# A change to a kernel

A Trainium2 kernel in Tile. Each change is traced through the code before it is run; then its result is given, and at the end why.

## The inputs

From the reference program:

~~~python
D_MODEL = 1024
BATCH = 1
SEQ = 256
DEPTH = 2
GRID_W = 64
CTX_LEN = 256
HEAD_DIM = 64
ATTN_WIDTH = D_MODEL // 2
N_Q_HEADS = ATTN_WIDTH // HEAD_DIM
N_KV_HEADS = N_Q_HEADS // 4
GQA_GROUP = N_Q_HEADS // N_KV_HEADS
KV_WIDTH = N_KV_HEADS * HEAD_DIM
POOL_WINDOWS = (2, 4, 8, 16)
N_POOL_GROUPS = len(POOL_WINDOWS)
POOL_WIDTH = D_MODEL // 4
POOL_GROUP = POOL_WIDTH // N_POOL_GROUPS
N_FOURIER_GROUPS = 4
FOURIER_WIDTH = D_MODEL // 4
FOURIER_GROUP = FOURIER_WIDTH // N_FOURIER_GROUPS
MIX_WIDTH = ATTN_WIDTH + POOL_WIDTH + FOURIER_WIDTH
Q_END = ATTN_WIDTH
K_END = Q_END + KV_WIDTH
KV_END = K_END + KV_WIDTH
POOL_END = KV_END + POOL_WIDTH
IN_WIDTH = POOL_END + FOURIER_WIDTH
D_FF = -(-8 * D_MODEL // (3 * 256)) * 256
Q_BLOCK = 128
ROPE_THETA = 10000.0
EPS = 1e-6
CONV_WIDTH = 512
CONV_K = 31
N_HEADS = 8
QK_DIM = 64
V_DIM = 2 * QK_DIM
ATTN_WIDTH_2 = N_HEADS * V_DIM
QK_COLS = N_HEADS * 2 * QK_DIM
D_FF_2 = 4 * D_MODEL
ROPE_BASE = 10000.0
CONV_OFF = 0
def setup_inputs(seed=0):
    out = dict(first_inputs(seed))
    for name, value in second_inputs(seed + 1).items():
        if name != "x":
            out[name + "_2"] = value
    return out
def setup_inputs(seed=0):
    import zlib
    import numpy as np
    out = dict(_drawn_inputs(seed))
    spreads = {}
    factors = {'b_ada': 2.813,
     'g_mix': 5.12,
     'g_ffn': 3.017,
     'q_gain': 8.0,
     'k_gain': 8.0,
     'pool_scale': 7.207,
     'norm1_g_2': 8.0,
     'b_gate_2': 64.0,
     'q_norm_g_2': 28.929,
     'k_norm_g_2': 25.067,
     'lam_q_2': 3.752,
     'lam_k_2': 3.771,
     'attn_norm_g_2': 64.0,
     'b_dw_2': 64.0,
     'conv_ln_g_2': 64.0,
     'conv_ln_b_2': 64.0,
     'norm2_g_2': 6.733}
    for name, (base, spread) in spreads.items():
        noise = np.random.default_rng([zlib.crc32(name.encode()), seed]).standard_normal(out[name].shape)
        drawn = base * np.exp(spread * noise) if base else spread * noise
        out[name] = __import__('jax').numpy.asarray(drawn.astype(out[name].dtype))
    for name, factor in factors.items():
        out[name] = (out[name] * factor).astype(out[name].dtype)
    return out
~~~

## The kernel

This version passes the check below. Parts that the changes do not touch are left out, as marked.

~~~python
import math
from contextlib import ExitStack
import numpy as np
import concourse.bass as bass
import concourse.tile as tile
from concourse import mybir
from concourse.masks import make_identity
from concourse._compat import with_exitstack
F32 = mybir.dt.float32
F32R = mybir.dt.float32r
AF = mybir.ActivationFunctionType
ALU = mybir.AluOpType
AX = mybir.AxisListType
PSUM = bass.MemoryType.PSUM
P = 128
D = 1024
# ... lines 17 to 49 stand in the diff
    def sb(self, tag, w=None, dt=F32):
        pool, n = self.pools[tag]
        t = pool.tile([P, n], dt, tag=tag, name=self.nm(tag))
        return t if w is None else t[:, :w]
    def act(self, w=None, dt=F32):
        return self.sb("act", w, dt)
    def ps(self, tag):
        return self.psum[tag].tile([P, 512], F32, tag=tag, name=self.nm("p" + tag))
    def const(self, shape, s, dt=F32):
        return self.cp.tile(shape, dt, tag=s, name=s)
    def layer(self, shape, s, **k):
# ... lines 61 to 81 stand in the diff
                hi.append(h[:, i * 256 : (i + 1) * 256])
                lo.append(l[:, i * 256 : (i + 1) * 256])
# ... lines 84 to 90 stand in the diff
        n = len(hi)
# ... lines 92 to 107 stand in the diff
        nc = self.nc
        hi, lo = self.wunits(src)
        xh, xl = xs
        n = len(hi)
        for pr in pairs:
            bank = self.ps("mm")
            for jj in range(2):
                o = bank[:, jj * 256 : jj * 256 + 256]
                t = slice((2 * pr + jj) * P, (2 * pr + jj + 1) * P)
                for k in range(n):
                    nc.tensor.matmul(o, lhsT=xh[k][:, t], rhs=hi[k], start=(k == 0), stop=False)
                    nc.tensor.matmul(o, lhsT=xh[k][:, t], rhs=lo[k], start=False, stop=False)
                    nc.tensor.matmul(o, lhsT=xl[k][:, t], rhs=hi[k], start=False, stop=(k == n - 1))
            evac(pr, bank)
    def split(self, hi, lo, src):
        self.nc.scalar.copy(hi, src)
        self.nc.vector.tensor_tensor(lo, src, hi.bitcast(F32), op=ALU.subtract)
    def split_act(self, src, dst, ch, nT):
        x, l = self.act(dt=F32R), self.act(dt=F32R)
        self.split(x, l, src)
        for b in range(len(ch)):
            dst[0].append(x[:, b * nT : (b + 1) * nT])
            dst[1].append(l[:, b * nT : (b + 1) * nT])
    def rpow(self, ss, w, inv, tag):
        m = self.sb(tag, w)
        self.nc.vector.tensor_scalar(m, ss, inv, EPS, op0=ALU.mult, op1=ALU.add)
        r = self.sb(tag, w)
        self.nc.gpsimd.tensor_tensor(r, m, self.mhalf[:, :w], op=ALU.pow)
        return r
    def setup(self):
        nc = self.nc
        self.ident = self.const([P, P], "ident")
        make_identity(nc, self.ident)
# ... lines 141 to 147 left out
        self.cv = {}
    def cond(self, sfx):
        nc, a = self.nc, self.a
        stg = self.sb("tmp")
        nc.gpsimd.dma_start(stg[0:8, 0:P], a["c" + sfx].rearrange("b (k p) -> (b k) p", p=P))
        nc.gpsimd.dma_start(stg[8:16, 0:P], a["c_ctx" + sfx].rearrange("(k p) -> k p", p=P))
        ps = self.ps("ms")
        nc.tensor.transpose(ps[:, :16], stg[:16, :P], self.ident[:16, :16])
# ... lines 156 to 158 left out
        nc.scalar.activation(t, c, AF.Tanh, scale=0.5)
        u = self.sb("ti")
        nc.vector.scalar_tensor_tensor(u, t, 1.0, c, op0=ALU.add, op1=ALU.mult)
        cv = self.layer([P, KC, 32], "cv", bufs=1)
        nc.gpsimd.memset(cv, 0.0)
        nc.vector.tensor_scalar(cv[:, :, 0:2], u.rearrange("p (s k) -> p k s", s=2), 0.5, None, op0=ALU.mult)
        self.cv[sfx] = cv
    def columns(self, name, parts):
        nc = self.nc
        stg = self.sb("tmp")
        n = 0
        for ap in parts:
            nc.gpsimd.dma_start(stg[n : n + ap.shape[0], 0:P], ap)
            n += ap.shape[0]
        ps = self.ps("ms")
        nc.tensor.transpose(ps[:, :n], stg[:n, :P], self.ident[:n, :n])
# ... lines 175 to 178 left out
        return ap.rearrange("(n p) -> n p", p=P)
    def ada_begin(self, sfx, i, bcol, g1, g2, h1, h2):
        A = self.layer([P, 48, 2], "ada")
        w = self.a["w_ada" + sfx][i]
        for u in (0, 4, 1, 5, 2, 6, 3, 7) + tuple(range(8, 24)):
            v = u // 4
            post = {1: ("sc", g1), 4: ("sc", g2), 2: ("ga", h1), 5: ("ga", h2)}.get(v)
            self.queue.append((A, u, w, sfx, bcol, post))
        return A
    def ada_step(self):
# ... lines 189 to 202 stand in the diff
        for t in range(2):
            nc.tensor.transpose(ps[:, 256 + t * P : 256 + (t + 1) * P], s[:, t * P : (t + 1) * P], self.ident)
        r = self.sb("ti", 4).rearrange("p (t s) -> p t s", s=2)
        nc.vector.tensor_reduce(r, ps[:, 256:].rearrange("p (t j q) -> p t q j", t=2, j=4)[:, :, 0:2, :],
                                axis=AX.X, op=ALU.add)
        o = A[:, 2 * u : 2 * u + 2, :]
        nc.vector.tensor_tensor(o, r, bcol[:, 2 * u : 2 * u + 2].unsqueeze(2).to_broadcast([P, 2, 2]), op=ALU.add)
        if post is None:
            return
        kind, v = post
        if kind == "sc":
            c = (2 * u) % 8
            nc.vector.scalar_tensor_tensor(o, o, 1.0, v[:, c : c + 2].unsqueeze(2).to_broadcast([P, 2, 2]),
                                           op0=ALU.add, op1=ALU.mult)
        elif v != 1.0:
            nc.vector.tensor_scalar(o, o, v, None, op0=ALU.mult)
    def tick(self, n=1):
        while n and self.queue:
            self.ada_step()
            n -= 1
    def need(self, A, units):
        while self.queue and any(q[0] is A and q[1] < units for q in self.queue):
# ... lines 225 to 238 stand in the diff
    def rstd_bcast(self, sq, nt, inv):
        nc = self.nc
        ss = self.ps("S")
        for j in range(nt):
            nc.tensor.matmul(ss[:, j : j + 1], lhsT=sq[:, j * P : (j + 1) * P], rhs=self.ones[:, 0:1],
                             start=True, stop=True)
        r = self.rpow(ss[:, :nt], nt, inv, "ti")
        R = self.ps("T")[:, : nt * P]
        for j in range(nt):
            nc.tensor.matmul(R[:, j * P : (j + 1) * P], lhsT=r[:, j : j + 1].to_broadcast([P, P]), rhs=self.ident,
                             start=True, stop=True)
        return R
    def sumsq(self, tiles, n):
        nc = self.nc
        acc = None
        for k, t in enumerate(tiles):
            sq = self.sb("tmp", n)
            nc.scalar.activation(sq, t[:, :n], AF.Square)
            if acc is None:
                acc = sq
            else:
                nc.vector.tensor_tensor(acc, acc, sq, op=ALU.add)
        return acc
    def norm(self, n, A, scb, shb):
        nc = self.nc
        R = self.rstd_bcast(self.sumsq(self.xT, n), n // P, 1.0 / D)
        hh, hl = [], []
        per = 512 // n
        for k in range(KC):
            if k % per == 0:
                h, l = self.act(dt=F32R), self.act(dt=F32R)
            t = self.sb("tmp", n)
            nc.vector.tensor_tensor(t, self.xT[k][:, :n], R, op=ALU.mult)
            for s in range(n // T):
                c = slice(s * T, (s + 1) * T)
                nc.scalar.activation(t[:, c], t[:, c], AF.Identity, bias=A[:, shb + k, s : s + 1],
                                     scale=A[:, scb + k, s : s + 1])
            o = slice((k % per) * n, (k % per + 1) * n)
# ... lines 277 to 280 left out
    def residual(self, k0, ch, ps, A, gb, nT):
        for b, m in enumerate(ch):
            k = k0 + m
            for s in range(nT // T):
                c = slice(s * T, (s + 1) * T)
                self.nc.vector.scalar_tensor_tensor(self.xT[k][:, c], ps[:, b * nT + s * T : b * nT + (s + 1) * T],
                                                    A[:, gb + k, s : s + 1], self.xT[k][:, c],
                                                    op0=ALU.mult, op1=ALU.add)
# ... lines 289 to 302 left out
    def heads(self, ps, n, pr, tab, dup=1):
        nc = self.nc
        G, cs, sn, inner = tab
        w = 2 * n * 64
        out = self.sb("zo")
        z = self.sb("hd", w)
        t3 = lambda x: x.rearrange("p (t c) -> p t c", t=2)
        h3 = lambda x: x.rearrange("p (h d) -> p h d", d=64)
        h4 = lambda x: x.rearrange("p (t h d) -> p t h d", t=2, d=64)
        nc.scalar.copy(t3(z), ps)
        sq = self.sb("hd", w)
        nc.scalar.activation(sq, z, AF.Square)
        ss = self.sb("th", 2 * n)
        nc.vector.tensor_reduce(ss, h3(sq), axis=AX.X, op=ALU.add)
        r = self.rpow(ss, 2 * n, 1.0 / 64, "th")
        y = self.sb("hd", w)
        if pr == 0:
            nc.gpsimd.tensor_tensor(h4(y), h4(z), cs.unsqueeze(2).to_broadcast([P, 2, n, 64]), op=ALU.mult)
            for s in range(2):
                for o in range(32 // inner):
                    a = o * 2 * inner + s * inner
                    b = o * 2 * inner + (1 - s) * inner
                    nc.vector.tensor_tensor(h4(sq)[:, :, :, a : a + inner], h4(z)[:, :, :, b : b + inner],
                                            sn[:, :, a : a + inner].unsqueeze(2).to_broadcast([P, 2, n, inner]),
                                            op=ALU.mult)
            nc.vector.tensor_tensor(y, y, sq, op=ALU.add)
        else:
            nc.gpsimd.tensor_tensor(h3(y), h3(z), G.unsqueeze(1).to_broadcast([P, 2 * n, 64]), op=ALU.mult)
        if dup == 1:
            nc.vector.tensor_tensor(h3(out), h3(y), r.unsqueeze(2).to_broadcast([P, 2 * n, 64]), op=ALU.mult)
        else:
            nc.vector.tensor_tensor(out.rearrange("p (h u d) -> p h u d", u=dup, d=64),
                                    h3(y).unsqueeze(2).to_broadcast([P, 2 * n, dup, 64]),
                                    r.unsqueeze(2).unsqueeze(3).to_broadcast([P, 2 * n, dup, 64]), op=ALU.mult)
        return out
    def to_feat(self, zs, c):
        ps = self.ps("ms")
        n = len(zs) * T
        for j in range(2 * len(zs)):
            self.nc.tensor.transpose(ps[:, j * P : (j + 1) * P], zs[j // 2][:, (j % 2) * 256 + c * P :][:, :P], self.ident)
        t = self.act()
        self.nc.scalar.copy(t[:, :n], ps[:, :n])
        return t
    def softmax_raw(self, qT, kT, half, q0, k0):
        nc = self.nc
        nk = 512 - k0
        d = slice(half * 64, half * 64 + 64)
        S = self.ps("S")[:, :nk]
        nc.tensor.matmul(S, lhsT=qT[d, q0 : q0 + P], rhs=kT[d, k0:512], start=True, stop=True)
        mx = self.sb("ta", 1)
        nc.vector.tensor_reduce(mx, S, axis=AX.X, op=ALU.max)
        nm = self.sb("ta", 1)
        nc.vector.tensor_scalar(nm, mx, -0.125, None, op0=ALU.mult)
        p = self.sb("ap", nk)
        rs = self.sb("ta", 1)
        nc.scalar.activation(p, S, AF.Exp, bias=nm, scale=0.125, accum_out=rs)
        ri = self.sb("ta", 1)
        nc.vector.reciprocal(ri, rs)
        return p, ri
    def transpose_p(self, p):
        nk = p.shape[1]
        ps = self.ps("T")
# ... lines 365 to 370 stand in the diff
    def block1_params(self, i):
        a = self.a
        pc = self.columns("p1", [self.rows(a["b_ada"][i]), self.rows(a["g_mix"][i]), self.rows(a["g_ffn"][i]),
                                 self.rows(a["pool_scale"][i])])
        return pc, self.ada_begin("", i, pc, pc[:, 48:56], pc[:, 56:64], 1.0, 0.5)
    def block1(self, i, pc, A):
        nc, a = self.nc, self.a
        upd = i == 0
        nT = 512 if upd else T
        streams = [0, 1] if upd else [0]
        self.need(A, 8)
        tabq = self.rope_tables(self.rope1, a["q_gain"][i], 16)
        tabk = self.rope_tables(self.rope1, a["k_gain"][i], 16)
        h = self.norm(512, A, 8, 0)
        w = a["w_in"][i]
        V = self.act()
        zk = []
        def ev_kv(pr, ps):
            p3 = ps.rearrange("p (t c) -> p t c", t=2)
            nc.scalar.copy(V[:, pr * 256 : pr * 256 + 256].rearrange("p (t c) -> p t c", t=2), p3[:, :, 128:256])
# ... lines 391 to 419 stand in the diff
        wg, wd = a["w_gate_up"][i], a["w_down"][i]
        F = wg.shape[1] // 2
        f0 = 0
        for nb in (8, 8, 6):
            fa = ([], [])
            for pr in range(nb // 2):
                col = (f0 + 2 * pr) * P
                us = []
                def ev_g(ch, ps):
                    t = self.sb("tmp")
                    nc.scalar.activation(t, ps, AF.Tanh, scale=0.5)
                    nc.vector.scalar_tensor_tensor(t, t, 1.0, ps, op0=ALU.add, op1=ALU.mult)
                    us.append(t)
                def ev_u(ch, ps):
                    t = us.pop(0)
                    nc.vector.tensor_tensor(t, t, ps, op=ALU.mult)
                    self.split_act(t, fa, ch, nT)
                self.proj(wg[:, col : col + 256], f, nT, ev_g)
                self.proj(wg[:, F + col : F + col + 256], f, nT, ev_u)
            for c in range(4):
                self.proj(wd[f0 * P : (f0 + nb) * P, c * 256 : c * 256 + 256], fa, nT,
                          lambda ch, ps, c=c: self.residual(c * 2, ch, ps, A, 40, nT))
            f0 += nb
    def attend1(self, c, qT, kT, V, streams, m):
# ... lines 444 to 470 stand in the diff
        for g in range(2):
            self.nc.gpsimd.dma_start(wb[g * 64 : g * 64 + 64, g * 64 : g * 64 + 64], src[g])
        return wb
    def pool_mix(self, i, up, streams, m, scol):
        nc, a = self.nc, self.a
        n = len(streams) * T
        band = [self.act() for _ in range(4)]
        for t in range(2):
            for b in range(2):
                nc.gpsimd.dma_start(band[t * 2 + b], a["band"][t * P : (t + 1) * P, b * 512 : (b + 1) * 512])
        for c in range(2):
            ps = self.ps("ms")
            for s in streams:
                for t in range(2):
                    for g in range(2):
                        nc.tensor.matmul(ps[g * 64 : g * 64 + 64, s * T : (s + 1) * T],
                                         lhsT=up[s][:, t * 256 + c * P + g * 64 :][:, :64],
                                         rhs=band[t * 2 + c][:, g * T : (g + 1) * T], start=(t == 0), stop=(t == 1))
            d = self.sb("tmp", n)
            nc.vector.tensor_copy(d, ps[:, :n])
            wb = self.blockdiag(a["w_pool"][i][2 * c : 2 * c + 2])
            py = self.ps("ms")[:, :n]
            nc.tensor.matmul(py, lhsT=wb, rhs=d, start=True, stop=True)
            nc.scalar.activation(d, py, AF.Copy, scale=scol[:, c : c + 1])
            x, l = self.act(n, F32R), self.act(n, F32R)
            self.split(x, l, d)
            m[0][4 + c], m[1][4 + c] = x, l
    def fourier_mix(self, i, uf, streams, m):
        nc, a = self.nc, self.a
        n = len(streams) * T
        dft = [self.act() for _ in range(2)]
        for t in range(2):
            nc.gpsimd.dma_start(dft[t], a["dft"][t * P : (t + 1) * P, :])
        dc = self.sb("po")
        nc.gpsimd.dma_start(dc, a["dftc"])
        for c in range(2):
            wb = self.blockdiag(a["w_four"][i][2 * c : 2 * c + 2])
            pm = self.ps("ms")
            for r in range(2):
                nc.tensor.matmul(pm[:, r * P : (r + 1) * P], lhsT=dc[:, r * P : (r + 1) * P], rhs=wb, start=True, stop=True)
            M = self.sb("po")
            nc.vector.tensor_copy(M, pm[:, :256])
            py = self.ps("po")[:, :n]
            for s in streams:
                pq = self.ps("ms")
                for t in range(2):
                    nc.tensor.matmul(pq, lhsT=uf[s][:, t * 256 + c * P :][:, :P], rhs=dft[t], start=(t == 0), stop=(t == 1))
                q = self.sb("tmp")
# ... lines 519 to 532 left out
    def block2(self, i, pc, wd, A):
        nc, a = self.nc, self.a
        upd = i == 0
        nT = 512 if upd else T
        ns = nT // T
# ... lines 538 to 543 left out
        bg, lng, lnb, ang = hb[:, 0:16], hb[:, 16:20], hb[:, 20:24], hb[:, 24:25]
        bdw = pc[:, 80:84]
        nc.vector.tensor_scalar(wd[:, :124], wd[:, :124], 0.5, None, op0=ALU.mult)
        tabq = self.rope_tables(self.rope2, a["q_norm_g_2"][i], 32)
        tabk = self.rope_tables(self.rope2, a["k_norm_g_2"][i], 32)
        lq, lk = self.sb("po", P), self.sb("po", P)
# ... lines 550 to 556 left out
        lam = self.layer([P, 1], "lam")
        nc.vector.tensor_tensor(lam, le[:, 0:1], le[:, 1:2], op=ALU.subtract)
        nc.vector.tensor_scalar(lam, lam, lam_init, None, op0=ALU.add)
        h = self.norm(512, A, 8, 0)
        w = a["w_in_2"][i]
        zp, zc = [], [None] * 4
        def glu(cp):
            ts = []
            def ev_g(ch, ps):
                t = self.act()
                nc.scalar.activation(t, ps, AF.Tanh, scale=0.5)
                ts.append(t)
            def ev_a(ch, ps):
                z = ts.pop(0)
                nc.vector.scalar_tensor_tensor(z, z, 1.0, ps, op0=ALU.add, op1=ALU.mult)
                for b in range(len(ch)):
                    zp.append(z[:, b * nT : (b + 1) * nT])
            self.proj(w[:, 512 + cp * 256 : 512 + cp * 256 + 256], h, nT, ev_g)
            self.proj(w[:, cp * 256 : cp * 256 + 256], h, nT, ev_a)
        def tap(c, t):
            if zc[c] is None:
                zc[c] = self.act(nT)
            av = zc[c].rearrange("p (s q) -> p s q", q=T)
            zv = zp[c].rearrange("p (s q) -> p s q", q=T)
            wt = wd[:, t * 4 + c : t * 4 + c + 1]
            d = t - 15
            if d == 0:
                nc.vector.tensor_scalar(av, zv, wt, bdw[:, c : c + 1], op0=ALU.mult, op1=ALU.add)
                return
            lo, hi = max(0, -d), min(T, T - d)
            nc.vector.scalar_tensor_tensor(av[:, :, lo:hi], zv[:, :, lo + d : hi + d], wt, av[:, :, lo:hi],
                                           op0=ALU.mult, op1=ALU.add)
        glu(0)
        glu(1)
        for c in range(4):
# ... lines 592 to 618 stand in the diff
        for c in range(4):
            nc.tensor.matmul(M, lhsT=self.lnw, rhs=zc[c], start=(c == 0), stop=(c == 3))
        for c in range(4):
            nc.vector.tensor_tensor(zc[c], zc[c], M, op=ALU.subtract)
        R = self.rstd_bcast(self.sumsq(zc, n), n // P, 1.0 / 512)
        cm = ([], [])
        for c in range(4):
            y = zc[c]
            nc.vector.tensor_tensor(y, y, R, op=ALU.mult)
            nc.scalar.activation(y, y, AF.Identity, bias=lnb[:, c : c + 1], scale=lng[:, c : c + 1])
            t = self.sb("tmp", n)
            nc.scalar.activation(t, y, AF.Tanh)
            nc.vector.scalar_tensor_tensor(y, t, 1.0, y, op0=ALU.add, op1=ALU.mult)
            x, l = self.act(n, F32R), self.act(n, F32R)
# ... lines 633 to 661 stand in the diff
            self.split(x, l, f)
            ax[0].append(x)
            ax[1].append(l)
        m = ([], [])
        def ev_m(ch, ps):
            t, u = ga.pop(0), uc.pop(0)
            gated(t, ps)
            nc.vector.tensor_tensor(t, t, u, op=ALU.add)
            self.split_act(t, m, ch, nT)
        for cp in range(4):
            self.proj(a["w_attn_out_2"][i][:, cp * 256 : cp * 256 + 256], ax, nT, ev_m)
        self.need(A, 12)
        for c in range(4):
            self.proj(a["w_out_2"][i][:, c * 256 : c * 256 + 256], m, nT,
                      lambda ch, ps, c=c: self.residual(c * 2, ch, ps, A, 16, nT))
        self.need(A, 20)
        f = self.norm(nT, A, 32, 24)
        self.need(A, 24)
        w1, w2 = a["w_mlp1_2"][i], a["w_mlp2_2"][i]
        for b in range(4):
            fa = ([], [])
            def ev(ch, ps):
                t = self.sb("tmp")
                nc.scalar.activation(t, ps, AF.Relu)
                nc.gpsimd.tensor_tensor(t, t, t, op=ALU.mult)
                self.split_act(t, fa, ch, nT)
            for pr in range(4):
                self.proj(w1[:, b * 1024 + pr * 256 : b * 1024 + pr * 256 + 256], f, nT, ev)
            for c in range(4):
                self.proj(w2[b * 1024 : (b + 1) * 1024, c * 256 : c * 256 + 256], fa, nT,
# ... lines 692 to 733 stand in the diff
        self.cond("")
        p10 = self.block1_params(0)
        self.load_tokens(a["x"][0], 0)
        self.load_tokens(a["ctx"][0], T)
        ropes = []
        for n in ("rope_1", "rope_2"):
            c = self.const([P, 2, 2, 64], n)
            nc.gpsimd.dma_start(c, a[n].rearrange("r (t p) d -> p r t d", p=P))
            ropes.append((c[:, 0], c[:, 1]))
# ... lines 743 to 750 left out
        if STOP >= 3:
            self.load_tokens(a["ctx_2"][0], T)
# ... lines 753 to 756 left out
        for t in range(2):
            for kh in range(2):
                ps = self.ps("S")
                for k in range(4):
                    nc.tensor.transpose(ps[:, k * P : (k + 1) * P], self.xT[kh * 4 + k][:, t * P : (t + 1) * P], self.ident)
                o = self.sb("tmp")
                nc.scalar.copy(o, ps)
                nc.sync.dma_start(self.out[0, t * P : (t + 1) * P, kh * 512 : (kh + 1) * 512], o)
@with_exitstack
def two_block_kernel(ctx: ExitStack, tc: tile.TileContext, a: dict, out: bass.AP):
    Net(ctx, tc, a, out).run()
def shape_constants():
    L, HD, GW = 256, 64, 64
    t = np.arange(L)
    row, col = (t // GW).astype(np.float32), (t % GW).astype(np.float32)
# ... lines 772 to 777 left out
    for g, w in enumerate((2, 4, 8, 16)):
        lo, hi = np.clip(t - w // 2, 0, L), np.clip(t + w - w // 2, 0, L)
# ... lines 780 to 782 left out
    ang = 2 * np.pi * (np.outer(t, t) % L) / L
    dft = np.concatenate([np.cos(ang), np.sin(ang)], 1)
    c = np.arange(HD)
    ang = 2 * np.pi * (np.outer(c, c) % HD) / HD
# ... lines 787 to 809 left out
~~~

## The check

Each version is built for the chip and then run in the instruction-level simulator with its race detector on. The run must end, and the outputs must be finite and agree with the reference within bounds. A version can fail by a data race, a semaphore race, a deadlock, NaN or inf, wrong values, a read of memory that it has not written, or a refusal by the build. The simulator fills memory that was never written with NaN and refuses most reads of bytes that still belong to an earlier tile. Tile gives a tile its slot at its first write; tiles of one tag take their slots in the order in which the code first writes them, while other ready work may be reordered; a deadlock over slots is found when the kernel is built.

## Change 1, to the kernel above

~~~diff
--- before.py
+++ after.py
@@ -17,33 +17,36 @@
 KC = 8
 T = 256
 EPS = 1e-6
-NACT = 43
+NACT = 38
 STOP = 4
+LAG = 2
 class Net:
     def __init__(self, ctx, tc, a, out):
         self.tc, self.nc, self.a, self.out = tc, tc.nc, a, out
         pool = lambda name, bufs, **k: ctx.enter_context(tc.tile_pool(name=name, bufs=bufs, **k))
         self.cp = pool("cp", 1)
-        self.raw = pool("raw", 2)
+        self.raw = pool("raw", 3)
         self.whp = pool("whp", 4)
         self.wlp = pool("wlp", 4)
         self.lay = pool("lay", 2)
         self.pools = {
             "act": (pool("act", NACT), 512),
-            "tmp": (pool("tmp", 6), 512),
-            "ap": (pool("ap", 7), 512),
+            "tmp": (pool("tmp", 5), 512),
+            "ap": (pool("ap", 11), 512),
             "hd": (pool("hd", 4), 512),
             "zo": (pool("zo", 3), 512),
             "po": (pool("po", 4), 256),
             "ti": (pool("ti", 8), 16),
             "th": (pool("th", 8), 16),
-            "ta": (pool("ta", 24), 16),
+            "ta": (pool("ta", 64), 16),
         }
         self.psum = {n: pool("ps" + n, b, space=PSUM) for n, b in
-                     (("mm", 3), ("S", 2), ("T", 1), ("po", 1), ("ms", 1))}
+                     (("mm", 2), ("S", 3), ("T", 1), ("po", 1), ("ms", 1))}
         self.n = 0
         self.queue = []
         self.bg = []
+        self.units = []
+        self.late = []
     def nm(self, s):
         self.n += 1
         return f"{s}_{self.n}"
@@ -61,21 +64,24 @@
         return self.lay.tile(shape, F32, tag=s, name=self.nm(s), **k)
     def soon(self):
         return self.tc.high_priority(100000)
+    def load(self, src):
+        m = src.shape[0] // P
+        raw = self.raw.tile([P, 1024], F32, tag="raw", name=self.nm("raw"))
+        self.nc.sync.dma_start(raw[:, : m * 256].rearrange("p (k n) -> p k n", n=256),
+                               src.rearrange("(k p) n -> p k n", p=P))
+        return raw
     def wunits(self, src):
         nc = self.nc
         kk = src.shape[0] // P
-        with self.soon():
-            raw = self.raw.tile([P, 2048], F32, tag="raw", name=self.nm("raw"))
-            rv = raw[:, : kk * 256].rearrange("p (k n) -> p k n", n=256)
-            nc.sync.dma_start(rv, src.rearrange("(k p) n -> p k n", p=P))
         hi, lo = [], []
         k = 0
         while k < kk:
             m = min(4, kk - k)
             with self.soon():
+                raw = self.load(src[k * P : (k + m) * P, :])
                 h = self.whp.tile([P, 1024], F32R, tag="wh", name=self.nm("wh"))
                 l = self.wlp.tile([P, 1024], F32R, tag="wl", name=self.nm("wl"))
-                r = raw[:, k * 256 : (k + m) * 256]
+                r = raw[:, : m * 256]
                 nc.scalar.copy(h[:, : m * 256], r)
                 nc.vector.tensor_tensor(l[:, : m * 256], r, h[:, : m * 256].bitcast(F32), op=ALU.subtract)
             for i in range(m):
@@ -84,7 +90,7 @@
             k += m
         self.tick()
         return hi, lo
-    def proj(self, src, xs, nT, evac):
+    def proj(self, src, xs, nT, evac, runs=None):
         nc = self.nc
         hi, lo = self.wunits(src)
         xh, xl = xs
@@ -92,16 +98,20 @@
         per = 512 // nT
         banks = [self.ps("mm") for _ in range(2 // per)]
         outs = [banks[i // per][:, (i % per) * nT : (i % per + 1) * nT] for i in range(2)]
-        step = 4 if per == 1 else n
-        for k0 in range(0, n, step):
+        if runs is None:
+            runs = [range(0, min(4, n)), range(4, n)]
+        order = [k for r in runs for k in r]
+        if per == 2:
+            runs = [order]
+        for run in runs:
             for i in range(2):
                 o = outs[i]
                 w = slice(i * P, (i + 1) * P)
-                for k in range(k0, min(n, k0 + step)):
+                for k in run:
                     a, b = xh[k][:, :nT], xl[k][:, :nT]
-                    nc.tensor.matmul(o, lhsT=hi[k][:, w], rhs=a, start=(k == 0), stop=False)
+                    nc.tensor.matmul(o, lhsT=hi[k][:, w], rhs=a, start=(k == order[0]), stop=False)
                     nc.tensor.matmul(o, lhsT=hi[k][:, w], rhs=b, start=False, stop=False)
-                    nc.tensor.matmul(o, lhsT=lo[k][:, w], rhs=a, start=False, stop=(k == n - 1))
+                    nc.tensor.matmul(o, lhsT=lo[k][:, w], rhs=a, start=False, stop=(k == order[-1]))
         for b, bank in enumerate(banks):
             evac(list(range(b * per, b * per + per)), bank)
     def projt(self, src, xs, pairs, evac):
@@ -189,14 +199,13 @@
         nc = self.nc
         A, u, w, sfx, bcol, post = self.queue.pop(0)
         with self.soon():
-            raw = self.raw.tile([P, 2048], F32, tag="raw", name=self.nm("raw"))
-            rv = raw.rearrange("p (k n) -> p k n", n=256)
-            nc.sync.dma_start(rv, w[:, u * 256 : (u + 1) * 256].rearrange("(k p) n -> p k n", p=P))
+            rv = [self.load(w[b * 512 : (b + 1) * 512, u * 256 : (u + 1) * 256]).rearrange("p (k n) -> p k n", n=256)
+                  for b in range(2)]
         ps = self.ps("ms")
         for i in range(2):
             for j in range(4):
                 k = 2 * j + i
-                nc.tensor.matmul(ps[32 * j : 32 * j + 32, :256], lhsT=self.cv[sfx][:, k, :], rhs=rv[:, k, :],
+                nc.tensor.matmul(ps[32 * j : 32 * j + 32, :256], lhsT=self.cv[sfx][:, k, :], rhs=rv[k // 4][:, k % 4, :],
                                  start=(i == 0), stop=(i == 1))
         s = self.sb("po")
         nc.vector.tensor_copy(s, ps[:, :256])
@@ -225,14 +234,16 @@
             self.ada_step()
     def load_tokens(self, src, c0):
         nc = self.nc
-        raw = self.raw.tile([P, 2048], F32, tag="raw", name=self.nm("xr"))
-        nc.sync.dma_start(raw.rearrange("p (t d) -> p t d", t=2), src.rearrange("(t p) d -> p t d", p=P))
+        raw = []
+        for t in range(2):
+            raw.append(self.raw.tile([P, 1024], F32, tag="raw", name=self.nm("xr")))
+            nc.sync.dma_start(raw[t], src[t * P : (t + 1) * P, :])
         for k in range(0, KC, 2):
             ps = self.ps("S")
             for kk in range(2):
                 for t in range(2):
                     o = (kk * 2 + t) * P
-                    nc.tensor.transpose(ps[:, o : o + P], raw[:, t * D + (k + kk) * P :][:, :P], self.ident)
+                    nc.tensor.transpose(ps[:, o : o + P], raw[t][:, (k + kk) * P :][:, :P], self.ident)
             for kk in range(2):
                 eng = nc.vector.tensor_copy if k % 4 else nc.scalar.copy
                 eng(self.xT[k + kk][:, c0 : c0 + T], ps[:, kk * 256 : (kk + 1) * 256])
@@ -365,6 +376,34 @@
         for c in range(nk // P):
             self.nc.tensor.transpose(ps[:, c * P : (c + 1) * P], p[:, c * P : (c + 1) * P], self.ident)
         return ps[:, :nk].rearrange("p (c q) -> p c q", q=P)
+    def pump(self, n):
+        for _ in range(n):
+            if not self.units:
+                break
+            a, b, c = self.units.pop(0)
+            a()
+            self.late.append((b, c))
+            self.stage()
+        if not self.units and n >= 100:
+            while any(x is not None for x in self.late):
+                self.stage(True)
+            self.late = []
+    def stage(self, drain=False):
+        L = self.late
+        nb = [i for i, x in enumerate(L) if x is not None and x[0] is not None]
+        if nb and (drain or len(nb) > LAG):
+            i = nb[0]
+            L[i][0]()
+            L[i] = (None, L[i][1])
+        nb = [i for i, x in enumerate(L) if x is not None and x[0] is not None]
+        nc_ = [i for i, x in enumerate(L) if x is not None and x[0] is None]
+        if nc_ and (len(nc_) > 1 or not nb):
+            i = nc_[0]
+            if L[i][1] is not None:
+                L[i][1]()
+            L[i] = None
+        while L and L[0] is None:
+            L.pop(0)
     def background(self, n):
         for _ in range(min(n, len(self.bg))):
             self.bg.pop(0)()
@@ -391,29 +430,33 @@
             zk.append(self.heads(p3[:, :, 0:128], 2, pr, tabk, dup=2))
         self.projt(w[:, 512:768], h, [0, 1], ev_kv)
         kT = [self.to_feat(zk, g) for g in range(2)]
+        m = ([None] * KC, [None] * KC)
         qT = []
         for gq in range(2):
             zq = []
             self.projt(w[:, gq * 256 : gq * 256 + 256], h, streams,
                        lambda pr, ps: zq.append(self.heads(ps.rearrange("p (t c) -> p t c", t=2), 4, pr, tabq)))
             qT += [self.to_feat(zq, cc) for cc in range(2)]
-        m = ([None] * KC, [None] * KC)
+            for c in range(2 * gq, 2 * gq + 2):
+                self.attend1(c, qT[c], kT[gq], V, streams, m)
+            self.pump(6)
         up, uf = [], []
         def side(col, dst):
             dst += [self.act() for _ in streams]
             self.projt(w[:, col : col + 256], h, streams, lambda pr, ps: nc.scalar.copy(dst[pr], ps))
-        self.attend1(0, qT[0], kT[0], V, streams, m)
         side(768, up)
-        self.attend1(1, qT[1], kT[0], V, streams, m)
+        self.pump(6)
         side(1024, uf)
-        self.attend1(2, qT[2], kT[1], V, streams, m)
+        self.pump(4)
         self.pool_mix(i, up, streams, m, pc[:, 64:66])
-        self.attend1(3, qT[3], kT[1], V, streams, m)
+        self.pump(4)
         self.fourier_mix(i, uf, streams, m)
+        self.pump(100)
         self.need(A, 12)
         for c in range(4):
             self.proj(a["w_out"][i][:, c * 256 : c * 256 + 256], m, nT,
-                      lambda ch, ps, c=c: self.residual(c * 2, ch, ps, A, 16, nT))
+                      lambda ch, ps, c=c: self.residual(c * 2, ch, ps, A, 16, nT),
+                      runs=[(0, 1, 2), (4, 5, 6, 7), (3,)])
         self.need(A, 20)
         f = self.norm(nT, A, 32, 24)
         self.need(A, 24)
@@ -444,27 +487,37 @@
         nc = self.nc
         g = c // 2
         x, l = self.act(dt=F32R), self.act(dt=F32R)
-        for s in streams:
+        m[0][c], m[1][c] = x, l
+        def group(s):
             k0 = s * T
             nkc = (512 - k0) // P
-            po = self.ps("po")[:, :T]
-            for half in range(2):
-                PT = [self.sb("ap") for _ in range(nkc // 2)]
-                for j in range(2):
-                    p, ri = self.softmax_raw(qT, kT, half, s * T + j * P, k0)
-                    nc.gpsimd.tensor_scalar(p, p, ri, None, op0=ALU.mult)
-                    tp = self.transpose_p(p)
-                    for b in range(nkc // 2):
-                        nc.scalar.copy(PT[b].rearrange("p (c q) -> p c q", q=T)[:, :, j * P : (j + 1) * P],
-                                       tp[:, 2 * b : 2 * b + 2, :])
+            st = {}
+            def pv():
+                po = self.ps("po")[:, :T]
                 for kc in range(nkc):
                     t = k0 // P + kc
-                    nc.tensor.matmul(po[half * 64 : half * 64 + 64, :],
-                                     lhsT=V[:, t * P + g * 64 : t * P + g * 64 + 64],
-                                     rhs=PT[kc // 2][:, (kc % 2) * T : (kc % 2 + 1) * T],
-                                     start=(kc == 0), stop=(kc == nkc - 1))
-            self.split(x[:, s * T : (s + 1) * T], l[:, s * T : (s + 1) * T], po)
-        m[0][c], m[1][c] = x, l
+                    for half in range(2):
+                        nc.tensor.matmul(po[half * 64 : half * 64 + 64, :],
+                                         lhsT=V[:, t * P + g * 64 : t * P + g * 64 + 64],
+                                         rhs=st["pt", half][kc // 2][:, (kc % 2) * T : (kc % 2 + 1) * T],
+                                         start=(kc == 0), stop=(kc == nkc - 1))
+                self.split(x[:, s * T : (s + 1) * T], l[:, s * T : (s + 1) * T], po)
+            for j in range(2):
+                for half in range(2):
+                    def A(j=j, half=half):
+                        p, ri = self.softmax_raw(qT, kT, half, s * T + j * P, k0)
+                        nc.vector.tensor_scalar(p, p, ri, None, op0=ALU.mult)
+                        st[j, half] = p
+                    def B(j=j, half=half):
+                        if j == 0:
+                            st["pt", half] = [self.sb("ap") for _ in range(nkc // 2)]
+                        tp = self.transpose_p(st[j, half])
+                        for b in range(nkc // 2):
+                            nc.scalar.copy(st["pt", half][b].rearrange("p (c q) -> p c q", q=T)[:, :, j * P : (j + 1) * P],
+                                           tp[:, 2 * b : 2 * b + 2, :])
+                    self.units.append((A, B, pv if j and half else None))
+        for s in streams:
+            group(s)
     def blockdiag(self, src):
         wb = self.sb("po", P)
         self.nc.gpsimd.memset(wb, 0.0)
@@ -592,27 +645,51 @@
             for t in [15] + [t for t in range(31) if t != 15]:
                 self.bg.append(lambda c=c, t=t: tap(c, t))
         am = []
-        def qkv(hp):
+        def gate(base, cp):
+            ts = []
+            def ev(ch, ps):
+                t = self.act()
+                for b, m in enumerate(ch):
+                    c = base + cp * 2 + m
+                    o = slice(b * nT, (b + 1) * nT)
+                    nc.scalar.activation(t[:, o], ps[:, o], AF.Tanh, scale=0.5, bias=bg[:, c : c + 1])
+                ts.append(t)
+            col = 4096 + (base // 8) * 1024 + cp * 256
+            self.proj(w[:, col : col + 256], h, nT, ev)
+            return ts
+        def gated(t, ps):
+            nc.vector.scalar_tensor_tensor(t, t, 1.0, ps, op0=ALU.add, op1=ALU.mult)
+        p3 = lambda ps: ps.rearrange("p (t c) -> p t c", t=2)
+        ga = []
+        def heads_group(hp):
             zk, zq = [], []
-            p3 = lambda ps: ps.rearrange("p (t c) -> p t c", t=2)
             c = hp * 256
-            self.projt(w[:, 2048 + c : 2304 + c], h, [0, 1], lambda pr, ps: zk.append(self.heads(p3(ps), 4, pr, tabk)))
-            kT = [self.to_feat(zk, hh) for hh in range(2)]
+            st = {}
+            def k_():
+                self.projt(w[:, 2048 + c : 2304 + c], h, [0, 1], lambda pr, ps: zk.append(self.heads(p3(ps), 4, pr, tabk)))
+                st["k"] = [self.to_feat(zk, hh) for hh in range(2)]
+            def q_():
+                self.projt(w[:, 1024 + c : 1280 + c], h, range(ns),
+                           lambda pr, ps: zq.append(self.heads(p3(ps), 4, pr, tabq)))
+                st["q"] = [self.to_feat(zq, hh) for hh in range(2)]
+            def v_():
+                V = [self.act() for _ in range(2)]
+                self.projt(w[:, 3072 + c : 3328 + c], h, [0, 1], lambda pr, ps: nc.scalar.copy(V[pr], ps))
+                for hh in range(2):
+                    self.attend2(hh, st["q"][hh], st["k"][hh], V, ns, am, lam, ang)
+            return [k_, q_, v_]
+        for f in heads_group(0):
+            f()
             self.background(4)
-            self.projt(w[:, 1024 + c : 1280 + c], h, range(ns), lambda pr, ps: zq.append(self.heads(p3(ps), 4, pr, tabq)))
-            qT = [self.to_feat(zq, hh) for hh in range(2)]
-            self.background(4)
-            V = [self.act() for _ in range(2)]
-            self.projt(w[:, 3072 + c : 3328 + c], h, [0, 1], lambda pr, ps: nc.scalar.copy(V[pr], ps))
-            self.background(4)
-            return qT, kT, V
-        cur = qkv(0)
         for hp in range(4):
-            qT, kT, V = cur
-            for hh in range(2):
-                if hh == 0 and hp < 3:
-                    cur = qkv(hp + 1)
-                self.attend2(hh, qT[hh], kT[hh], V, ns, am, lam, ang)
+            fill = heads_group(hp + 1) if hp < 3 else [lambda c=c: ga.extend(gate(8, c)) for c in range(4)]
+            n = 4 * ns
+            for q, f in enumerate(fill):
+                self.pump(n * (q + 1) // (len(fill) + 1) - n * q // (len(fill) + 1))
+                f()
+                self.background(4)
+            self.pump(n - n * len(fill) // (len(fill) + 1))
+        self.pump(100)
         self.background(len(self.bg))
         n = nT
         M = self.ps("T")[:, :n]
@@ -633,29 +710,13 @@
             self.split(x, l, y)
             cm[0].append(x)
             cm[1].append(l)
-        def gate(base, cp):
-            ts = []
-            def ev(ch, ps):
-                t = self.act()
-                for b, m in enumerate(ch):
-                    c = base + cp * 2 + m
-                    o = slice(b * nT, (b + 1) * nT)
-                    nc.scalar.activation(t[:, o], ps[:, o], AF.Tanh, scale=0.5, bias=bg[:, c : c + 1])
-                ts.append(t)
-            col = 4096 + (base // 8) * 1024 + cp * 256
-            self.proj(w[:, col : col + 256], h, nT, ev)
-            return ts
-        def gated(t, ps):
-            nc.vector.scalar_tensor_tensor(t, t, 1.0, ps, op0=ALU.add, op1=ALU.mult)
-        uc, ga = [], []
+        uc = []
         for cp in range(4):
             ts = gate(0, cp)
             uc += ts
             ts = list(ts)
             self.proj(a["w_conv_out_2"][i][:, cp * 256 : cp * 256 + 256], cm, nT,
                       lambda ch, ps: gated(ts.pop(0), ps))
-        for cp in range(4):
-            ga += gate(8, cp)
         ax = ([], [])
         for f in am:
             x, l = self.act(nT, F32R), self.act(nT, F32R)
@@ -692,42 +753,57 @@
                           lambda ch, ps, c=c: self.residual(c * 2, ch, ps, A, 40, nT))
     def attend2(self, hh, qT, kT, V, ns, am, lam, ang):
         nc = self.nc
-        af = self.act(ns * T)
-        for s in range(ns):
+        st = {}
+        def group(s):
             k0 = s * T
             nkc = (512 - k0) // P
-            po = self.ps("po")
+            nk = nkc * P
+            lo = {}
+            def post():
+                o = self.sb("po")
+                nc.scalar.copy(o, lo["po"][:, :256])
+                sq = self.sb("po")
+                ss = self.sb("ta", 2)
+                nc.scalar.activation(sq, o, AF.Square)
+                nc.vector.tensor_reduce(ss, sq.rearrange("p (j d) -> p j d", d=P), axis=AX.X, op=ALU.add)
+                r = self.rpow(ss, 2, 1.0 / P, "ta")
+                nc.vector.tensor_tensor(o.rearrange("p (j d) -> p j d", d=P), o.rearrange("p (j d) -> p j d", d=P),
+                                        r.unsqueeze(2).to_broadcast([P, 2, P]), op=ALU.mult)
+                pt = self.ps("T")
+                for j in range(2):
+                    nc.tensor.transpose(pt[:, j * P : (j + 1) * P], o[:, j * P : (j + 1) * P], self.ident)
+                nc.scalar.activation(st["af"][:, s * T : (s + 1) * T], pt[:, :256], AF.Copy, scale=ang)
             for j in range(2):
-                q0 = s * T + j * P
-                p1, r1 = self.softmax_raw(qT, kT, 0, q0, k0)
-                p2, r2 = self.softmax_raw(qT, kT, 1, q0, k0)
-                lr = self.sb("ta", 1)
-                nc.vector.tensor_tensor(lr, r2, lam, op=ALU.mult)
-                nc.gpsimd.tensor_scalar(p2, p2, lr, None, op0=ALU.mult)
-                nc.vector.scalar_tensor_tensor(p1, p1, r1, p2, op0=ALU.mult, op1=ALU.subtract)
-                tp = self.transpose_p(p1)
-                W = self.sb("ap", nkc * P)
-                nc.scalar.copy(W.rearrange("p (c q) -> p c q", q=P), tp)
-                for kc in range(nkc):
-                    t = k0 // P + kc
-                    nc.tensor.matmul(po[:, j * P : (j + 1) * P], lhsT=W[:, kc * P : (kc + 1) * P],
-                                     rhs=V[t // 2][:, (t % 2) * 256 + hh * P :][:, :P],
-                                     start=(kc == 0), stop=(kc == nkc - 1))
-                self.background(3)
-            o = self.sb("po")
-            nc.scalar.copy(o, po[:, :256])
-            sq = self.sb("po")
-            ss = self.sb("ta", 2)
-            nc.scalar.activation(sq, o, AF.Square)
-            nc.vector.tensor_reduce(ss, sq.rearrange("p (j d) -> p j d", d=P), axis=AX.X, op=ALU.add)
-            r = self.rpow(ss, 2, 1.0 / P, "ta")
-            nc.vector.tensor_tensor(o.rearrange("p (j d) -> p j d", d=P), o.rearrange("p (j d) -> p j d", d=P),
-                                    r.unsqueeze(2).to_broadcast([P, 2, P]), op=ALU.mult)
-            pt = self.ps("T")
-            for j in range(2):
-                nc.tensor.transpose(pt[:, j * P : (j + 1) * P], o[:, j * P : (j + 1) * P], self.ident)
-            nc.scalar.activation(af[:, s * T : (s + 1) * T], pt[:, :256], AF.Copy, scale=ang)
-        am.append(af)
+                def A(j=j):
+                    if s == 0 and j == 0:
+                        st["af"] = self.act(ns * T)
+                        am.append(st["af"])
+                    q0 = s * T + j * P
+                    p1, r1 = self.softmax_raw(qT, kT, 0, q0, k0)
+                    p2, r2 = self.softmax_raw(qT, kT, 1, q0, k0)
+                    lr = self.sb("ta", 1)
+                    nc.vector.tensor_tensor(lr, r2, lam, op=ALU.mult)
+                    nc.vector.tensor_scalar(p2, p2, lr, None, op0=ALU.mult)
+                    nc.vector.scalar_tensor_tensor(p1, p1, r1, p2, op0=ALU.mult, op1=ALU.subtract)
+                    lo[j] = p1
+                def B(j=j):
+                    tp = self.transpose_p(lo[j])
+                    lo["W", j] = self.sb("ap", nk)
+                    nc.scalar.copy(lo["W", j].rearrange("p (c q) -> p c q", q=P), tp)
+                def C(j=j):
+                    if j == 0:
+                        lo["po"] = self.ps("po")
+                    for kc in range(nkc):
+                        t = k0 // P + kc
+                        nc.tensor.matmul(lo["po"][:, j * P : (j + 1) * P], lhsT=lo["W", j][:, kc * P : (kc + 1) * P],
+                                         rhs=V[t // 2][:, (t % 2) * 256 + hh * P :][:, :P],
+                                         start=(kc == 0), stop=(kc == nkc - 1))
+                    if j == 1:
+                        post()
+                    self.background(3)
+                self.units.append((A, B, C))
+        for s in range(ns):
+            group(s)
     def run(self):
         nc, a = self.nc, self.a
         self.setup()
~~~

### Trace

1. Hunks in order.
 - Pools: `NACT` 43→38, `raw` 2→3 of half width, `tmp` 6→5, `ap` 7→11, `ta` 24→64; PSUM `mm` 3→2, `S` 2→3; new lists `units`, `late`; `LAG = 2`.
 - `load`/`wunits`: `raw` becomes [P, 1024], one load per four k.
 - `proj`: takes `runs`; start/stop follow `order`.
 - `ada_step`, `load_tokens`: two `raw` tiles each.
 - `pump`/`stage`: run A, B and C closures late.
 - `block1`: `attend1` queues units, pumped between projections; `w_out` uses `runs`.
 - `attend1`: A, B, `pv` closures; the `po` groups interleave by half; the scaling moves to VectorE.
 - `block2`: `gate`/`gated` move up, `heads_group` replaces `qkv`, and the `gate(8, c)` calls run as fill for hp = 3, before the convolution norm.
 - `attend2`: A, B, C, `post` closures; `am` is appended in A.

2. PSUM and SBUF space. Banks: 2+3+1+1+1 = 8, the bank count the Trainium skill's PSUM page gives. SBUF per partition: `raw` 16→12 KiB, `act` −10 KiB, `tmp` −2, `ap` +8, `ta` +40×64 B = 2.5 KiB (5 KiB if each tile is padded to 128 B). The net falls, so space closes.

3. `raw` shapes. In `load`, m ≤ 4 gives 4×256 = 1024 columns, which fits. In `ada_step`, `rv[k // 4][:, k % 4, :]` with k = 0..7 picks block 0 for rows 0–511 and block 1 for 512–1023, matching the load. Two `raw` tiles are live there and three slots exist. `load_tokens` also holds two. Closed.

4. `proj` order. Does any k lose its start flag? For n = 8 by default, order = 0..7: start at 0, stop at 7. For n = 6 the runs are 0–3 and 4–5; for n = 4 the second run is empty. With `runs=[(0,1,2),(4,5,6,7),(3,)]`, start falls on 0 and stop on 3, with all eight covered. For nT = 512 the two outputs are in two banks. For nT = 256 they share one, and `runs = [order]` finishes output 0 before output 1's start clears the bits. The data of output 0 stays, since only bits are cleared.

5. `attend1`'s `pv`. Two groups are open in one bank, at partitions 0–63 and 64–127. The Trainium skill's PSUM page says `first_mm` clears bank × 32-partition quadrants written and that groups in different quadrants are independent. Each half is two whole quadrants of its own, so the interleaving is sound.

6. `stage` order. After the third A, three B's are pending, which exceeds `LAG`, so B of unit 1 runs. C of unit 1 waits until two C's are pending, after B of unit 2. Hence B count = A−2 and C count = A−3. `pump(100)` drains the rest. B of j = 0 creates `st["pt", half]` before j = 1 uses it, and `pv` belongs to the fourth unit, whose B precedes it. Names exist before their reads.

7. `ap` slots. Block 1 at worst: three `p` tiles, four `PT` of the finished group, two `PT` of the next: 9 of 11. Block 2: three `p1`, one `p2`, two `W`: 6. Closed. The `po` bank is taken in C of j = 0 and read in `post` at C of j = 1; C's run in order, so one buffer serves.

8. `act` in block 1, i = 0. `norm(512, …)` has per = 1, so each of 8 k takes `h, l`: 16 tiles. At `side(1024, uf)`, after 16 pumped A's at most 12 more than needed matter little: h 16, V 1, kT ≤ 2, qT ≤ 4, m about 4, up 2, uf 2 = 31 at most. Correction of wording: the A count there is 6+6 = 12 when `uf` is written, which leaves the bound of 31 unchanged. The FFN holds f 16 and fa 16 = 32. Block 1 fits 38.

9. `act` in block 2, i = 0 (nT = 512, ns = 2), during the head loop. h 16; zp and zc together 5 while taps run; each head group kT 2, qT 2, V 2; `am` one tile per `attend2`. At hp = 2, `v_` of the next group: cur kT 1, qT 1, V 2; next 6; am 5: 16+5+4+6+5 = 36. This fits, by two slots.

10. hp = 3, with `fill = [lambda c=c: ga.extend(gate(8, c)) for c in range(4)]`. For nT = 512, `proj` has two banks and calls `evac` twice, each taking `t = self.act()`, so `ga` grows by 2 per call and ends at 8. At `gate(8, 3)`: h 16, zc 4, kT 1, qT 1, V 2, am 7, ga 8 = 39. Is that already a deadlock? The last kT and qT can be freed by the remaining A's, which need no new `act` tile and may be reordered ahead. Freed, the count is 16+4+2+7+8 = 37. This place need not lock.

11. Next, the convolution norm: `x, l = self.act(n, F32R), self.act(n, F32R)` for c = 0..3. Entering, the live tiles are h 16, zc 4, am 8, ga 8 = 36.
 - c = 0: x and l make 38; after `split`, zc[0] is free: 37.
 - c = 1: x makes 38; l has no slot.
 What could free one? zc[1] is read by `split`'s subtract, which writes that very l. zc[2], zc[3] are read by their own later splits, whose tiles come after l in the tag's order. cm[0] is read by `w_conv_out_2`, after all of cm is written.
 h: its last readers are the matmuls of `gate(0, cp)` for cp = 3; their earlier evacuations write new `act` tiles later in the order, and `mm` has only two banks, so they cannot run through. am is read by `for f in am`, which writes new `act` tiles. ga is read in `ev_m`, after `ax`. Every release lies behind l's first write.

12. Does a miscount explain it? The demand further on is larger: with `uc` complete and cm unread, h 16 + am 8 + ga 8 + cm 8 + uc 8 = 48. In the earlier order `ga` came after cm was released: h 16 + am 8 + cm 8 + uc 8 = 40, then h 16 + am 8 + uc 8 + ga 8 = 40, both under 43. So the same count agrees with the old constant. The change adds 8 tiles of overlap and removes 5 slots. The lines left out in `block2` (538–543, 550–556) can only add to the count.

13. `block2(1)`, nT = 256: `proj` evacuates once, so `ga` is 4 tiles of [P, 512]; zp/zc, am and cm keep one tile each per item, and h stays 16. It does not matter after step 11, which is met at i = 0.

14. Weighing. The loads, `proj` order, PSUM groups, `ap` and the unit order close. The `act` tag does not: at the second `x, l` pair of the convolution norm all 38 slots are held by tiles whose releases wait on later first writes. This follows on every schedule, since first writes of `act` keep their order and no other work that can be reordered ahead frees an `act` slot. The call of `block2` with i = 0 is among lines left out, but the kernel's result needs it. The forecast is a slot deadlock found at build.

Verdict before the run: it deadlocks (chance of passing: 4 in 100).

### Result

The version deadlocked.

~~~text
DeadlockException: Deadlock detected!
Tile pmm_3006_14025 (needed by I-14027, InstMatmult from kernel.py::112) is waiting for a slot of tag 'mm' of pool 'psmm' (bufs=2); all of that tag's slots are held by pmm_2994_13945, pmm_2995_13946.
Tile act_2976_13892 (needed by I-13894, InstTensorTensor from kernel.py::134) is waiting for a slot of tag 'act' of pool 'act' (bufs=38); all of that tag's slots are held by act_1910_9635, act_1911_9636, act_1913_9643, act_1914_9644, act_1916_9651, act_1917_9652, act_1919_9659, act_1920_9660, act_1922_9667, act_1923_9668, act_1925_9675, act_1926_9676, act_1928_9683, act_1929_9684, act_1931_9691, act_1932_9692, act_2068_10539, act_2188_11026, act_2241_11254, act_2279_11351, act_2416_11896, act_2454_11984, act_2507_12220, act_2644_12761, act_2645_12764, act_2735_13087, act_2770_13224, act_2771_1 [cut]
Tile wh_3034_14195 (needed by I-14197, InstTensorCopy from kernel.py::85) is waiting for a slot of tag 'wh' of pool 'whp' (bufs=4); all of that tag's slots are held by wh_2999_14001, wh_3009_14055, wh_3012_14061, wh_3024_14141.
Tile raw_3048_14293 (needed by I-14294, InstDMACopy from kernel.py::70) is waiting for a slot of tag 'raw' of pool 'raw' (bufs=3); all of that tag's slots are held by raw_3033_14193, raw_3036_14199, raw_3043_14259.
If the tiles on a line above must be live at the same time, raise bufs= for their tag or give some of them another tag.
  line 883, in kernel: build(nc, arrays)
  line 875, in build: with tile.TileContext(nc, schedule_with_timeline_sim=True) as tc:
~~~

## Trying a fix

Step 11 found it: act_2976, needed by the subtract in `split`, finds all 38 `act` slots held, in a list that is cut. Step 12's overlap of 48 must shrink by ten. `ap` (11) and `hd` (4) hold equally wide tiles and stand idle after `pump(100)`.

~~~diff
--- before.py
+++ after.py
@@ -646,8 +646,8 @@
                 self.bg.append(lambda c=c, t=t: tap(c, t))
         am = []
-        def gate(base, cp):
+        def gate(base, cp, tag="act"):
             ts = []
             def ev(ch, ps):
-                t = self.act()
+                t = self.sb(tag)
                 for b, m in enumerate(ch):
                     c = base + cp * 2 + m
@@ -707,5 +707,5 @@
             nc.scalar.activation(t, y, AF.Tanh)
             nc.vector.scalar_tensor_tensor(y, t, 1.0, y, op0=ALU.add, op1=ALU.mult)
-            x, l = self.act(n, F32R), self.act(n, F32R)
+            x, l = self.sb("ap", n, F32R), self.sb("ap", n, F32R)
             self.split(x, l, y)
             cm[0].append(x)
@@ -713,5 +713,5 @@
         uc = []
         for cp in range(4):
-            ts = gate(0, cp)
+            ts = gate(0, cp, "hd" if cp < 2 else "act")
             uc += ts
             ts = list(ts)
~~~

The eight `cm` tiles fit the 11 `ap` slots, and four `uc` tiles fill the four `hd` slots. `act` then peaks at h 16 + am 8 + ga 8 + uc 4 = 36 of 38; later `ax` with `m` reaches about 34, the MLP 32. No pool grows, so space is unchanged. The next attention writes `ap` and `hd` only after these tiles' last uses. The remaining risk is a count in left-out lines or a numerical fault that the build failure hid. Chance of passing: 84 in 100.

The patched version passed the check.

The run confirms that the build finds an order and the outputs agree in simulation; the patched version was not run on a chip. The patch cures the fault and keeps the early `gate(8, c)` fill; it gives up nothing the change set out to do. Two numbers of the try fail: "must shrink by ten" (the forced peak was 46, so eight) and "peaks at [...] 36", since in code order step 10's place already counts 39, of which the last kT and qT can be freed early.

## Why change 1 failed

The deciding rule is the one stated for Tile: first writes of one tag keep code order, so a first write that finds every slot held waits for ever if each release depends on a later first write of that tag. Before the change `ga` was first written only after `w_conv_out_2` had read `cm`, and 43 slots covered the forced peak of 39. The change moved `ga` ahead of `cm` and took five slots.

On a chip. The build stops while the instructions are being ordered, so no program exists and nothing reaches a chip.

The trace in hindsight. The verdict before the run was right, and step 11 decided it.

False steps:
- Step 8, "A count there is 6+6 = 12": `pump(6)` runs twice in the gq loop and once after `side(768, up)`, so 18. Its bound of 31 stands.
- Step 12, "with `uc` complete and cm unread, h 16 ... = 48": the `gate(0, 3)` matmuls can finish and free h before its two evacuations, so the forced peak is 46. In the order before the change neither sum of "40" is forced: the first is 39, since `gate(8, cp)` still needs h but three `mm` banks let the last `w_conv_out_2` matmuls finish with cm once `uc` has 7 tiles, and the second is 37; both stay under 43.
- Step 13, "zp/zc, am and cm keep one tile each per item": at nT = 256 two `zp` entries share one tile.

Step 14 rested on the left-out call of `block2`. The run confirms step 10's view that its place need not lock: the build got past `gate(8, c)`.

To carry over. When a change moves producers earlier and cuts a tag's slots, add up the tiles of that tag still waiting for a later reader at each new first write, and, where they fill the slots, check whether any release can come without a later first write of that tag, directly or through another tag's slots; such a release may stand later in the code.
